# A change to a kernel

A Trainium2 kernel in Tile. Each change is traced through the code before it is run; then its result is given, and at the end why.

## The inputs

From the reference program:

~~~python
D_MODEL = 1024
BATCH = 1
SEQ = 2048
DEPTH = 1
CONV_WIDTH = D_MODEL // 2
CONV_K = 3
RWKV_WIDTH = D_MODEL - CONV_WIDTH
HEAD_SIZE = 64
RWKV_HEADS = RWKV_WIDTH // HEAD_SIZE
D_DECAY_LORA = 64
D_AAA_LORA = 64
D_GATE_LORA = 128
D_FF = -(-8 * D_MODEL // (3 * 256)) * 256
N_MOD = 6
DEEPNORM_ALPHA = (2.0 * DEPTH) ** 0.25
DEEPNORM_BETA = (8.0 * DEPTH) ** -0.25
LN_EPS = 1e-5
GN_EPS = 64e-5
N_CONV_COLS = 3 * CONV_WIDTH
N_SHIFT_COLS = 3 * RWKV_WIDTH + D_DECAY_LORA + D_AAA_LORA + D_GATE_LORA
N_IN_COLS = N_CONV_COLS + N_SHIFT_COLS
kernel_name = "hymba_conv_rwkv7_deepnorm_adaln"
_drawn_inputs = setup_inputs
def setup_inputs(seed: int = 0) -> dict:
    key = jax.random.key(seed)
    ks = jax.random.split(key, 24)
    def nrm(k, shape, scale):
        return jax.random.normal(k, shape, jnp.float32) * scale
    L, D = DEPTH, D_MODEL
    return {
        "x": nrm(ks[0], (BATCH, SEQ, D), 1.0),
        "c": nrm(ks[1], (BATCH, D), 1.0),
        "w_mod": nrm(ks[2], (L, D, N_MOD * D), 0.1 * D ** -0.5),
        "b_mod": nrm(ks[3], (L, N_MOD * D), 0.02),
        "w_in": nrm(ks[4], (L, D, N_IN_COLS), D ** -0.5),
        "conv_w": nrm(ks[5], (L, CONV_K, CONV_WIDTH), CONV_K ** -0.5),
        "mu_shift": jax.random.uniform(ks[6], (L, N_SHIFT_COLS), jnp.float32),
        "w0": jax.random.uniform(ks[7], (L, RWKV_WIDTH), jnp.float32, -5.0, -1.0),
        "w_decay_up": nrm(ks[8], (L, D_DECAY_LORA, RWKV_WIDTH), 0.1 * D_DECAY_LORA ** -0.5),
        "a0": nrm(ks[9], (L, RWKV_WIDTH), 0.1),
        "a_up": nrm(ks[10], (L, D_AAA_LORA, RWKV_WIDTH), 0.1 * D_AAA_LORA ** -0.5),
        "g_up": nrm(ks[11], (L, D_GATE_LORA, RWKV_WIDTH), D_GATE_LORA ** -0.5),
        "k_k": 0.85 + nrm(ks[12], (L, RWKV_WIDTH), 0.02),
        "k_a": 1.0 + nrm(ks[13], (L, RWKV_WIDTH), 0.02),
        "r_k": nrm(ks[14], (L, RWKV_HEADS, HEAD_SIZE), 0.1),
        "lnx_g": 1.0 + nrm(ks[15], (L, RWKV_WIDTH), 0.02),
        "lnx_b": nrm(ks[16], (L, RWKV_WIDTH), 0.02),
        "w_out": nrm(ks[17], (L, D, D), DEEPNORM_BETA * D ** -0.5),
        "ln1_g": 1.0 + nrm(ks[18], (L, D), 0.02),
        "ln1_b": nrm(ks[19], (L, D), 0.02),
        "w_ffn_in": nrm(ks[20], (L, D, 2 * D_FF), D ** -0.5),
        "w_ffn_out": nrm(ks[21], (L, D_FF, D), DEEPNORM_BETA * D_FF ** -0.5),
        "ln2_g": 1.0 + nrm(ks[22], (L, D), 0.02),
        "ln2_b": nrm(ks[23], (L, D), 0.02),
    }
def setup_inputs(seed=0):
    import zlib
    import numpy as np
    out = dict(_drawn_inputs(seed))
    spreads = {}
    factors = {'w_decay_up': 8.0,
     'a0': 7.069,
     'a_up': 7.212,
     'k_k': 32.986,
     'k_a': 8.0,
     'lnx_g': 23.344,
     'lnx_b': 24.348,
     'ln1_g': 2.793,
     'ln1_b': 2.72,
     'ln2_g': 7.95,
     'ln2_b': 8.219}
    for name, (base, spread) in spreads.items():
        noise = np.random.default_rng([zlib.crc32(name.encode()), seed]).standard_normal(out[name].shape)
        drawn = base * np.exp(spread * noise) if base else spread * noise
        out[name] = __import__('jax').numpy.asarray(drawn.astype(out[name].dtype))
    for name, factor in factors.items():
        out[name] = (out[name] * factor).astype(out[name].dtype)
    return out
~~~

## The kernel

This version passes the check below. Parts that the changes do not touch are left out, as marked.

~~~python
import math
from contextlib import ExitStack
import concourse.bass as bass
import concourse.tile as tile
from concourse import mybir
from concourse._compat import with_exitstack
F32 = mybir.dt.float32
F32R = mybir.dt.float32r
AF = mybir.ActivationFunctionType
ALU = mybir.AluOpType
AX = mybir.AxisListType
PSUM = bass.MemoryType.PSUM
DRAM = bass.MemoryType.DRAM
P = 128
D = 1024
KT = D // P
S = 2048
DFF = 2816
FT = DFF // P
NQ = 4
QT = S // NQ
# ... lines 22 to 27 stand in the diff
KAPPA = 0.5 * math.exp(-0.5)
V_W0, V_A0, V_KK, V_KA, V_RK, V_LG, V_LB = 0, 4, 8, 12, 16, 20, 24
V_MU = 28
V_CW = 42
V_LN1G, V_LN1B = 54, 62
V_BMOD = 70
NV = 118
K_ID, K_BLK, K_MASK, K_ONE, K_RST = 0, 128, 256, 512, 640
NK = 1152
@with_exitstack
def kernel_body(
# ... lines 39 to 55 left out
    dbg=None,
):
    nc = tc.nc
    act, dve, pool, pe = nc.scalar, nc.vector, nc.gpsimd, nc.tensor
    load = nc.sync.dma_start
# ... lines 61 to 70 stand in the diff
    load(out=cs, in_=cT)
    kst = const.tile([P, NK], F32, name="kst")
    load(out=kst, in_=cst)
    ident = kst[:, K_ID:K_ID + P]
    blk = kst[:, K_BLK:K_BLK + P]
    mask = kst[:, K_MASK:K_MASK + 2 * P]
    ones = kst[:, K_ONE:K_ONE + P]
    rst = kst[:, K_RST:K_RST + QT]
    nhalf = const.tile([P, 16], F32, name="nhalf")
    dve.memset(nhalf, -0.5)
    pmod = const.tile([P, 48], F32, name="pmod")
    s_c = const.tile([P, KT], F32, name="s_c")
    th_c = const.tile([P, KT], F32, name="th_c")
    act.activation(th_c, cs, AF.Tanh, scale=0.5)
    dve.scalar_tensor_tensor(out=s_c, in0=th_c, scalar=1.0, in1=cs, op0=ALU.add, op1=ALU.mult)
# ... lines 86 to 104 stand in the diff
            dve.tensor_tensor(out=pmod[:, j * 8:j * 8 + 8], in0=ps[:, :KT],
                              in1=vecs[:, V_BMOD + j * 8:V_BMOD + j * 8 + 8], op=ALU.add)
        else:
            for n in range(2):
# ... lines 109 to 117 stand in the diff
    def mm3(ps, lh, ll, rh, rl, start, stop):
# ... lines 119 to 133 stand in the diff
        hvec = rw.tile([P, 24], F32, name="hvec")
        w0h, a0h, kkh, nkk, kah, omka = (hvec[:, 4 * i:4 * i + 4] for i in range(6))
        dve.tensor_scalar(w0h, vecs[:, V_W0:V_W0 + 4], 0.5, None, ALU.mult)
        dve.tensor_scalar(a0h, vecs[:, V_A0:V_A0 + 4], 0.5, None, ALU.mult)
        dve.tensor_scalar(kkh, vecs[:, V_KK:V_KK + 4], 0.5, None, ALU.mult)
        dve.tensor_scalar(nkk, vecs[:, V_KK:V_KK + 4], -1.0, None, ALU.mult)
# ... lines 140 to 154 stand in the diff
        dve.memset(carry, 0.0)
        zcar = rw.tile([P, 4, 2], F32, name="zcar")
        dve.memset(zcar, 0.0)
        Sst = [rw.tile([P, C], F32, name=f"Sst{i}") for i in range(NHP)]
        for i in range(NHP):
            pool.memset(Sst[i], 0.0)
        Az = rw.tile([P, NC_Q, 2, C], F32, name="Az")
        pool.memset(Az, 0.0)
        Rzs = [rw.tile([P, NC_Q, 2, C], F32, name=f"Rz{i}") for i in range(2)]
        for i in range(2):
            pool.memset(Rzs[i], 0.0)
# ... lines 166 to 187 stand in the diff
            a = t2k("A", "A", 2)
            act.activation(a, ps, AF.Identity, scale=omu[:, i:i + 1])
            m = mu[:, i:i + 1]
            dve.scalar_tensor_tensor(out=o[:, 1:QT], in0=ps[:, 0:QT - 1], scalar=m, in1=a[:, 1:QT],
                                     op0=ALU.mult, op1=ALU.add)
            dve.scalar_tensor_tensor(out=o[:, 0:1], in0=carry[:, i:i + 1], scalar=m, in1=a[:, 0:1],
                                     op0=ALU.mult, op1=ALU.add)
            act.copy(out=carry[:, i:i + 1], in_=ps[:, QT - 1:QT])
        def c3(ap):
            return ap.rearrange("p (c t) -> p c t", t=C)
# ... lines 198 to 206 stand in the diff
            shifted(ps_v, 8 + hp, v)
            pool.tensor_copy(vx[:, QT:QT + C], vx[:, 0:C])
            cols = slice(hp * P, (hp + 1) * P)
            psz = mm_tile("z" + u)
            mm3(psz, uph[0:64, cols], upl[0:64, cols], th[0:64, :], tl[0:64, :], True, True)
# ... lines 212 to 218 stand in the diff
            act.activation(Pc[:, :, 1:C + 1], c3(cum), AF.Exp, scale=-KAPPA)
            Pi = t2k("Pi", "Pi" + u)
            act.activation(Pi, cum, AF.Exp, scale=KAPPA)
            psa = mm_tile("a" + u)
            mm3(psa, uph[64:128, cols], upl[64:128, cols], th[64:128, :], tl[64:128, :], True, True)
# ... lines 224 to 231 left out
            pss = psum.tile([P, NC_Q], F32, tag="rb", name="ss" + u, bufs=2)
# ... lines 233 to 248 left out
            for h, eng in ((0, dve), (1, pool)):
                hr = slice(h * 64, h * 64 + 64)
                b0 = C * h
                k0 = C - b0
                eng.tensor_tensor(out=BK[hr, :, b0:b0 + C], in0=c3(kP[hr]), in1=c3(nb[hr]), op=ALU.mult)
# ... lines 254 to 262 stand in the diff
            VU = rw.tile([P, 2, NC_Q + 1, C], F32, tag="VU", name="VU" + u, bufs=1)
            for c4 in range(NC_Q // 4):
                ps = psum.tile([P, 4, P], F32, tag="rb", name=f"pv{u}_{c4}", bufs=2)
                for ci in range(4):
                    c = 4 * c4 + ci
# ... lines 268 to 275 stand in the diff
            for c2 in range(NC_Q // 2):
                ps = psum.tile([P, 2, 2, 2, C], F32, tag="rb", name=f"sc{u}_{c2}", bufs=2)
                for ci in range(2):
                    c = 2 * c2 + ci
                    for i, z in enumerate((Az, Rz)):
                        pe.matmul(ps[:, ci, i].rearrange("p h t -> p (h t)"), BK[:, c, :],
                                  z[:, c].rearrange("p h t -> p (h t)"), start=True, stop=True)
                dve.tensor_tensor(
# ... lines 284 to 290 stand in the diff
                                   in1=rn2[hr].unsqueeze(2).to_broadcast([64, NC_Q, C]), op=ALU.mult)
            for h in range(2):
                hr = slice(h * 64, h * 64 + 64)
                act.copy(out=ST[hr, :, 0, h, :], in_=Az[hr, :, h, :])
# ... lines 295 to 298 left out
                ps = psum.tile([P, 4, P], F32, tag="rb", name=f"bt{u}_{c4}", bufs=2)
# ... lines 300 to 305 left out
            for b in range(4):
                p0 = b * 32
                t0 = (b % 2) * 32
# ... lines 309 to 315 left out
            pr = rw.tile([P, 256], F32, tag="pr", name="pr" + u, bufs=1)
# ... lines 317 to 322 left out
            load(out=Gd.rearrange("b c (j r) t -> r (b c) j t", r=4), in_=G)
            for b in range(4):
                p0 = b * 32
                t0 = (b % 2) * 32
                load(out=Gf[p0:p0 + 32, :, t0:t0 + 32], in_=Gd[b].rearrange("c j t -> j c t"))
# ... lines 328 to 334 stand in the diff
                    pe.matmul(psq[p0 + 32:p0 + 64, c, :], Np[p0:p0 + 32, c, 32:64], GT[p0:p0 + 32, c, :],
                              start=True, stop=True)
# ... lines 337 to 343 stand in the diff
                    pe.matmul(psg[p0:p0 + 32, c, :], Q[p0 + 32:p0 + 64, c, :], Gf[p0 + 32:p0 + 64, c, 32:64],
                              start=True, stop=True)
            for h in range(2):
                p0 = h * 64
                act.copy(out=Gf[p0:p0 + 32, :, 32:64], in_=psg[p0:p0 + 32])
            for h in range(2):
                hr = slice(h * 64, h * 64 + 64)
# ... lines 351 to 362 stand in the diff
                dve.tensor_scalar(VU[0:64, 0, slot(0, c), :], psU[0:64, :], rn2[0:64, c:c + 1], None, ALU.mult)
                act.activation(VU[64:128, 1, c, :], psU[64:128, :], AF.Identity, scale=rn2[64:128, c:c + 1])
                SP = rw.tile([P, C], F32, tag="SP", name=f"sp{u}_{c}", bufs=2)
# ... lines 366 to 372 stand in the diff
                if c < NC_Q - 1:
                    for h in range(2):
                        hr = slice(h * 64, h * 64 + 64)
                        dve.scalar_tensor_tensor(out=VS[hr, h, c + 1, :], in0=psS[hr, :], scalar=Pc[hr, c, C:C + 1],
                                                 in1=SP[hr, :], op0=ALU.mult, op1=ALU.add)
# ... lines 378 to 380 left out
                t0 = (c % 2) * 64
                for h in range(2):
                    hr = slice(h * 64, h * 64 + 64)
                    yo = psY[t0:t0 + 64, c // 2, h, :]
# ... lines 385 to 387 left out
            ms = rw.tile([P, NC_Q], F32, tag="ms", name="ms" + u, bufs=2)
            dve.tensor_reduce(out=ms, in_=y8, axis=AX.X, op=ALU.add)
            pool.tensor_scalar(ms, ms, -1.0 / C, None, ALU.mult)
            yc = rw.tile([P, NC_Q, C], F32, tag="yc", name="yc" + u, bufs=1)
            dve.tensor_tensor(out=yc, in0=y8, in1=ms.unsqueeze(2).to_broadcast([P, NC_Q, C]), op=ALU.add)
            ysq = rw.tile([P, NC_Q, C], F32, tag="yo", name="ysq" + u, bufs=1)
            act.activation(ysq, yc, AF.Square)
            vs = rw.tile([P, NC_Q], F32, tag="vs", name="vs" + u, bufs=2)
            dve.tensor_reduce(out=vs, in_=ysq, axis=AX.X, op=ALU.add)
# ... lines 397 to 403 stand in the diff
            act.activation(yo, psT.rearrange("p c t -> p (c t)"), AF.Identity, scale=vecs[:, V_LG + hp:V_LG + hp + 1],
                           bias=vecs[:, V_LB + hp:V_LB + hp + 1])
            pool.tensor_tensor(out=yo, in0=yo, in1=bv, op=ALU.add)
            psG = psum.tile([P, 512], F32, tag="y", name="g" + u, bufs=1)
# ... lines 408 to 420 stand in the diff
            pool.tensor_copy(zcar[:, g, :], z[:, QT:QT + 2])
            w = [vecs[:, V_CW + 4 * j + g:V_CW + 4 * j + g + 1] for j in range(3)]
            t = t2k("cg", f"zc{q}_{g}")
# ... lines 424 to 619 stand in the diff
        return np.ascontiguousarray(a)
    inp = {k: np.asarray(v) for k, v in inp.items()}
    col = lambda a: a.reshape(-1, P).T
    vec = np.concatenate(
# ... lines 624 to 641 left out
    b_mod = inp["b_mod"][0].reshape(6, D)
    w_in = inp["w_in"][0]
    return dict(
        xT=c(inp["x"][0].T).reshape(KT, P, S),
        x=c(inp["x"][0]),
        cT=c(col(inp["c"][0])),
        wmod=c(inp["w_mod"][0].reshape(KT, P, 6, D).transpose(2, 0, 1, 3)),
        vec=c(vec),
# ... lines 650 to 659 stand in the diff
_OUTS = [((1, S, D), "float32")]
def kernel(**inputs):
# ... lines 662 to 668 left out
    for name, a in _arrays(inputs).items():
        arrays[f"in_{name}_dram"] = a
        args.append(nc.dram_tensor(f"in_{name}_dram", a.shape, _mybir.dt.from_np(a.dtype), kind="ExternalInput").ap())
# ... lines 672 to 678 stand in the diff
    return got[0]
~~~

## The check

Each version is built for the chip and then run in the instruction-level simulator with its race detector on. The run must end, and the outputs must be finite and agree with the reference within bounds. A version can fail by a data race, a semaphore race, a deadlock, NaN or inf, wrong values, a read of memory that it has not written, or a refusal by the build. The simulator fills memory that was never written with NaN and refuses most reads of bytes that still belong to an earlier tile. Tile gives a tile its slot at its first write; tiles of one tag take their slots in the order in which the code first writes them, while other ready work may be reordered; a deadlock over slots is found when the kernel is built.

## Change 1, to the kernel above

~~~diff
--- before.py
+++ after.py
@@ -22,6 +22,15 @@
 C = 64
 NC_Q = QT // C
 NHP = 4
+HB = 17
+HT = 1024
+FB = 2
+ORDER = (
+    ("u0", "u1", "c0", "c1", "m2", "u2", "u3", "c2", "c3", "m3", "m4"),
+    ("u0", "u1", "c0", "c1", "m5", "u2", "u3", "c2", "c3", "o0"),
+    ("u0", "u1", "c0", "c1", "u2", "u3", "c2", "c3", "o1"),
+    ("u0", "u1", "c0", "u2", "u3", "c1", "c2", "c3", "o2"),
+)
 ALPHA = 2.0 ** 0.25
 LN_EPS = 1e-5
 GN_EPS = 64e-5
@@ -61,10 +70,10 @@
     const = ctx.enter_context(tc.tile_pool(name="const", bufs=1))
     dram = ctx.enter_context(tc.tile_pool(name="dram", bufs=1, space=DRAM))
     psum = ctx.enter_context(tc.tile_pool(name="psum", bufs=1, space=PSUM))
-    yT = dram.tile([S // P, P, KT, P], F32, name="yT")
+    yT = dram.tile([KT, P, S], F32, name="yT")
     h2d = dram.tile([KT, P, S], F32, name="h2d")
-    r1d = dram.tile([S, D], F32, name="r1d")
-    gtd = dram.tile([2, D], F32, name="gtd")
+    xhd = dram.tile([S, D], F32, name="xhd")
+    gtd = dram.tile([D], F32, name="gtd")
     vecs = const.tile([P, NV], F32, name="vecs")
     load(out=vecs, in_=vec)
     cs = const.tile([P, KT], F32, name="cs")
@@ -86,19 +95,19 @@
     dve.tensor_scalar(s_c, s_c, 0.5, None, ALU.mult)
     def mm_tile(name):
         return psum.tile([P, 512], F32, tag="mm", name=name, bufs=3)
-    def mod_block(j, wpool, apool, row=None):
+    def mod_block(j, wpool, apool, row=False):
         acc = apool.tile([P, D], F32, tag="Ns", name=f"macc{j}", bufs=1)
         for kt in range(KT):
             for n in range(2):
                 ns = slice(n * 512, (n + 1) * 512)
-                w = wpool.tile([P, 512], F32, tag="raw", name=f"wm{j}_{kt}_{n}", bufs=4)
+                w = apool.tile([P, 512], F32, tag="wm", name=f"wm{j}_{kt}_{n}", bufs=2)
                 load(out=w, in_=wmod[j, kt, :, ns])
                 if kt == 0:
                     dve.tensor_scalar(acc[:, ns], w, s_c[:, 0:1], None, ALU.mult)
                 else:
                     dve.scalar_tensor_tensor(out=acc[:, ns], in0=w, scalar=s_c[:, kt:kt + 1], in1=acc[:, ns],
                                              op0=ALU.mult, op1=ALU.add)
-        if row is None:
+        if not row:
             ps = mm_tile(f"psm{j}")
             for n in range(KT):
                 pe.matmul(ps[:, n:n + 1], acc[:, n * P:(n + 1) * P], ones[:, 0:1], start=True, stop=True)
@@ -109,9 +118,9 @@
                 ps = mm_tile(f"psm{j}_{n}")
                 pe.matmul(ps, ones, acc[:, n * 512:(n + 1) * 512], start=True, stop=True)
                 br = apool.tile([1, 512], F32, tag="xr", name=f"br{j}_{n}", bufs=2)
-                load(out=br, in_=rows[4 + row, n * 512:(n + 1) * 512].unsqueeze(0))
+                load(out=br, in_=rows[4, n * 512:(n + 1) * 512].unsqueeze(0))
                 dve.scalar_tensor_tensor(out=br, in0=ps[0:1, :], scalar=1.0, in1=br, op0=ALU.add, op1=ALU.add)
-                load(out=gtd[row, n * 512:(n + 1) * 512].unsqueeze(0), in_=br)
+                load(out=gtd[n * 512:(n + 1) * 512].unsqueeze(0), in_=br)
     def split(hi, lo, raw, lo_eng=None):
         act.copy(out=hi, in_=raw)
         (lo_eng or pool).tensor_sub(lo, raw, hi)
@@ -119,15 +128,85 @@
         pe.matmul(ps, lh, rh, start=start, stop=False)
         pe.matmul(ps, lh, rl, start=False, stop=False)
         pe.matmul(ps, ll, rh, start=False, stop=stop)
+    wp = ctx.enter_context(tc.tile_pool(name="wp", bufs=1))
+    hp_ = ctx.enter_context(tc.tile_pool(name="hp", bufs=1))
+    lnp = ctx.enter_context(tc.tile_pool(name="lnp", bufs=1))
+    s2 = const.tile([P, 8], F32, name="s2")
+    b2 = const.tile([P, 8], F32, name="b2")
+    def f512(tag, name, bufs, dt=F32):
+        return wp.tile([P, 512], dt, tag=tag, name=name, bufs=bufs)
+    def half_weight(src, name):
+        raw = f512("raw", "r" + name, 3)
+        load(out=raw, in_=src)
+        wh = f512("wh", "h" + name, 4, F32R)
+        wl = f512("wl", "l" + name, 4, F32R)
+        split(wh, wl, raw)
+        return wh, wl
+    def dense(w, name, mov):
+        ps = mm_tile("d" + name)
+        for h in range(2):
+            wh, wl = half_weight(w[:, 4 * h:4 * h + 4, :].rearrange("p k c -> p (k c)"), f"{name}_{h}")
+            for k in range(4):
+                kk, ks = 4 * h + k, slice(k * P, (k + 1) * P)
+                mm3(ps, wh[:, ks], wl[:, ks], mov[kk][0], mov[kk][1], kk == 0, kk == KT - 1)
+        return ps
+    def hpair(name):
+        return [hp_.tile([P, QT], F32R, tag="hT", name=name + x, bufs=HB) for x in "hl"]
+    def norm_stats(z, u):
+        st = lnp.tile([P, 2, 6], F32, tag="st", name="st" + u, bufs=2)
+        for n in range(2):
+            dve.bn_stats(out=st[:, n, :], in_=z[:, n * 512:(n + 1) * 512])
+        mv = lnp.tile([P, 2], F32, tag="mv", name="mv" + u, bufs=2)
+        dve.bn_aggr(out=mv, in_=st)
+        rs = lnp.tile([P, 2], F32, tag="rs", name="rs" + u, bufs=2)
+        pool.tensor_scalar(rs[:, 0:1], mv[:, 1:2], LN_EPS, None, ALU.add)
+        pool.tensor_tensor(out=rs[:, 0:1], in0=rs[:, 0:1], in1=nhalf[:, 0:1], op=ALU.pow)
+        dve.scalar_tensor_tensor(out=rs[:, 1:2], in0=mv[:, 0:1], scalar=-1.0, in1=rs[:, 0:1],
+                                 op0=ALU.mult, op1=ALU.mult)
+        return rs
+    def out_proj(q):
+        qs = slice(q * QT, (q + 1) * QT)
+        ys = []
+        for k in range(KT):
+            raw = lnp.tile([P, QT], F32, tag="xr", name=f"yr{q}_{k}", bufs=2)
+            load(out=raw, in_=yT[k, :, qs])
+            hi, lo = hpair(f"y{q}_{k}")
+            split(hi, lo, raw, dve)
+            ys.append((hi, lo))
+        xz = lnp.tile([P, 4, D], F32, tag="xz", name=f"xz{q}", bufs=1)
+        load(out=xz, in_=x[qs, :].rearrange("(a p) d -> p a d", p=P))
+        for n in range(KT):
+            ps = dense(wout[n], f"o{q}_{n}", ys)
+            mt = lnp.tile([P, QT], F32, tag="mt", name=f"mt{q}_{n}", bufs=2)
+            act.activation(mt, ps, AF.Identity, scale=gt1p[:, n:n + 1])
+            pst = psum.tile([P, 4, P], F32, tag="rb", name=f"mtt{q}_{n}", bufs=2)
+            for a in range(4):
+                pe.transpose(pst[:, a, :], mt[:, a * P:(a + 1) * P], ident)
+            xs = xz[:, :, n * P:(n + 1) * P]
+            dve.scalar_tensor_tensor(out=xs, in0=xs, scalar=ALPHA, in1=pst, op0=ALU.mult, op1=ALU.add)
+        for a in range(4):
+            z = xz[:, a, :]
+            rs = norm_stats(z, f"a{q}_{a}")
+            act.activation(z, z, AF.Identity, scale=rs[:, 0:1], bias=rs[:, 1:2])
+            t0 = q * QT + a * P
+            load(out=xhd[t0:t0 + P, :], in_=z)
+            hb = lnp.tile([P, KT, P], F32, tag="hb", name=f"hb{q}_{a}", bufs=1)
+            for n in range(2):
+                ps = psum.tile([P, 4, P], F32, tag="rb", name=f"ht{q}_{a}_{n}", bufs=2)
+                for i in range(4):
+                    k = 4 * n + i
+                    pe.transpose(ps[:, i, :], z[:, k * P:(k + 1) * P], ident)
+                for i in range(4):
+                    k = 4 * n + i
+                    act.activation(hb[:, k, :], ps[:, i, :], AF.Identity, scale=s2[:, k:k + 1], bias=b2[:, k:k + 1])
+            load(out=h2d[:, :, t0:t0 + P].rearrange("k p t -> p k t"), in_=hb)
     with ExitStack() as ph1:
-        wp = ph1.enter_context(tc.tile_pool(name="wp1", bufs=1))
-        hp_ = ph1.enter_context(tc.tile_pool(name="hp1", bufs=1))
         rw = ph1.enter_context(tc.tile_pool(name="rw", bufs=1))
         dsc = ph1.enter_context(tc.tile_pool(name="dsc", bufs=1, space=DRAM))
         mod_block(1, wp, rw)
         mod_block(0, wp, rw)
         dve.tensor_scalar(pmod[:, 8:16], pmod[:, 8:16], 1.0, None, ALU.add)
-        sh1, sc1p = pmod[:, 0:8], pmod[:, 8:16]
+        sh1, sc1p, gt1p, sh2, sc2 = (pmod[:, 8 * i:8 * i + 8] for i in range(5))
         omu = rw.tile([P, 14], F32, name="omu")
         dve.tensor_scalar(omu, vecs[:, V_MU:V_MU + 14], -1.0, 1.0, ALU.mult, ALU.add)
         mu = vecs[:, V_MU:V_MU + 14]
@@ -140,15 +219,12 @@
         dve.tensor_scalar(kah, vecs[:, V_KA:V_KA + 4], 0.5, None, ALU.mult)
         dve.tensor_scalar(omka, vecs[:, V_KA:V_KA + 4], -0.5, 1.0, ALU.mult, ALU.add)
         k_k = vecs[:, V_KK:V_KK + 4]
-        blkrk = rw.tile([P, 4, P], F32, name="blkrk")
-        for hp in range(NHP):
-            dve.tensor_scalar(blkrk[:, hp, :], blk, vecs[:, V_RK + hp:V_RK + hp + 1], None, ALU.mult)
         uph = rw.tile([P, 512], F32R, name="uph")
         upl = rw.tile([P, 512], F32R, name="upl")
         guh = rw.tile([P, 512], F32R, name="guh")
         gul = rw.tile([P, 512], F32R, name="gul")
         for hi, lo, src in ((uph, upl, wup), (guh, gul, gup)):
-            raw = wp.tile([P, 512], F32, tag="raw", name="upraw", bufs=4)
+            raw = f512("raw", "upraw", 3)
             load(out=raw, in_=src)
             split(hi, lo, raw)
         carry = rw.tile([P, 14], F32, name="carry")
@@ -166,22 +242,6 @@
         Gfs = [rw.tile([P, NC_Q, C], F32, name=f"Gf{i}") for i in range(2)]
         for i in range(2):
             pool.memset(Gfs[i], 0.0)
-        def weight(i, q, h):
-            ks = slice(4 * h, 4 * h + 4)
-            raw = wp.tile([P, 4, P], F32, tag="raw", name=f"wr{q}_{i}_{h}", bufs=4)
-            load(out=raw, in_=win[i, :, ks, :])
-            wh = wp.tile([P, 4, P], F32R, tag="wh", name=f"wh{q}_{i}_{h}", bufs=4)
-            wl = wp.tile([P, 4, P], F32R, tag="wl", name=f"wl{q}_{i}_{h}", bufs=4)
-            split(wh, wl, raw)
-            return wh, wl
-        def dense(i, q, hT):
-            ps = mm_tile(f"d{q}_{i}")
-            for h in range(2):
-                wh, wl = weight(i, q, h)
-                for k in range(4):
-                    kk = 4 * h + k
-                    mm3(ps, wh[:, k, :], wl[:, k, :], hT[kk][0], hT[kk][1], kk == 0, kk == KT - 1)
-            return ps
         def t2k(tag, name, bufs=1, dt=F32):
             return rw.tile([P, QT], dt, tag=tag, name=name, bufs=bufs)
         def shifted(ps, i, o):
@@ -198,9 +258,9 @@
         def unit(q, hp, ps_r, ps_k, ps_v, lo):
             u = f"{q}_{hp}"
             th, tl, sgh, sgl = lo
-            r = t2k("r", "r" + u, 2)
+            r = t2k("r", "r" + u, 1)
             shifted(ps_r, hp, r)
-            kx = t2k("k", "k" + u, 2)
+            kx = t2k("k", "k" + u, 1)
             shifted(ps_k, 4 + hp, kx)
             vx = rw.tile([P, QT + C], F32, tag="v", name="v" + u, bufs=1)
             v = vx[:, 0:QT]
@@ -212,7 +272,7 @@
             tz = t2k("tz", "tz" + u)
             act.activation(tz, psz, AF.Tanh, bias=w0h[:, hp:hp + 1], scale=0.5)
             dve.tensor_scalar(tz, tz, 1.0, None, ALU.add)
-            cum = t2k("cum", "cum" + u)
+            cum = tz
             dve.tensor_tensor_scan(cum, rst, tz, 0.0, op0=ALU.mult, op1=ALU.add)
             Pc = rw.tile([P, NC_Q, C + 1], F32, tag="Pc", name="Pc" + u, bufs=2)
             pool.memset(Pc[:, :, 0:1], 1.0)
@@ -254,9 +314,10 @@
                 eng.tensor_tensor(out=BK[hr, :, k0:k0 + C], in0=c3(kP[hr]), in1=c3(mk[hr]), op=ALU.mult)
             rk = t2k("sq", "rk" + u)
             pool.tensor_tensor(out=rk, in0=kx, in1=mk, op=ALU.mult)
-            pool.tensor_tensor(out=rk, in0=rk, in1=r, op=ALU.mult)
+            dve.scalar_tensor_tensor(out=rk, in0=rk, scalar=vecs[:, V_RK + hp:V_RK + hp + 1], in1=r,
+                                     op0=ALU.mult, op1=ALU.mult)
             psb = mm_tile("b" + u)
-            pe.matmul(psb, blkrk[:, hp, :], rk, start=True, stop=True)
+            pe.matmul(psb, blk, rk, start=True, stop=True)
             bv = t2k("bv", "bv" + u, 2)
             dve.tensor_tensor(out=bv, in0=psb, in1=v, op=ALU.mult)
             VS = rw.tile([P, 2, NC_Q + 1, C], F32, tag="VS", name="VS" + u, bufs=2)
@@ -268,8 +329,8 @@
                     pe.transpose(ps[:, ci, :], vx[:, c * C:c * C + P], ident)
                 act.copy(out=VS[64:128, 0, 4 * c4 + 1:4 * c4 + 5], in_=ps[64:128, :, 0:C])
                 act.copy(out=VS[0:64, 1, 4 * c4:4 * c4 + 4], in_=ps[0:64, :, C:2 * C])
-            pool.tensor_copy(VU[64:128, 0, 1:9], VS[64:128, 0, 1:9])
-            pool.tensor_copy(VU[0:64, 1, 0:8], VS[0:64, 1, 0:8])
+            act.copy(out=VU[64:128, 0, 1:9], in_=VS[64:128, 0, 1:9])
+            act.copy(out=VU[0:64, 1, 0:8], in_=VS[0:64, 1, 0:8])
             def slot(h, c):
                 return NC_Q if h == 0 and c == 0 else c
             ST = rw.tile([P, NC_Q, 2, 2, C], F32, tag="ST", name="ST" + u, bufs=2)
@@ -284,7 +345,7 @@
                     out=ST[:, 2 * c2:2 * c2 + 2].rearrange("p c i h t -> p c (i h t)"),
                     in0=ps.rearrange("p c i h t -> p c (i h t)"),
                     in1=mask.unsqueeze(1).to_broadcast([P, 2, 2 * P]), op=ALU.mult)
-            Np = rw.tile([P, NC_Q, C], F32, tag="Np", name="Np" + u, bufs=2)
+            Np = rw.tile([P, NC_Q, C], F32, tag="Np", name="Np" + u, bufs=1)
             for h in range(2):
                 hr = slice(h * 64, h * 64 + 64)
                 dve.tensor_tensor(out=Np[hr], in0=ST[hr, :, 0, h, :],
@@ -328,7 +389,7 @@
             GT = rw.tile([P, NC_Q, 32], F32, tag="G", name="GT" + u, bufs=1)
             dve.transpose(out=GT, in_=Gf[:, :, 0:32])
             Q = rw.tile([P, NC_Q, 32], F32, tag="pr", name="Q" + u, bufs=1)
-            psq = psum.tile([P, NC_Q, 32], F32, tag="rb", name="pq" + u, bufs=2)
+            psq = psum.tile([P, NC_Q, 32], F32, tag=f"ch{hp % 2}", name="pq" + u, bufs=1)
             for c in range(NC_Q):
                 for h in range(2):
                     p0 = h * 64
@@ -337,7 +398,7 @@
             for h in range(2):
                 p0 = h * 64
                 act.copy(out=Q[p0 + 32:p0 + 64], in_=psq[p0 + 32:p0 + 64])
-            psg = psum.tile([P, NC_Q, 32], F32, tag="rb", name="pg" + u, bufs=2)
+            psg = psum.tile([P, NC_Q, 32], F32, tag=f"ch{hp % 2}", name="pg" + u, bufs=1)
             for c in range(NC_Q):
                 for h in range(2):
                     p0 = h * 64
@@ -351,12 +412,12 @@
                 pool.tensor_copy(VS[hr, h, slot(h, 0), :], Sst[hp][hr])
             psY = psum.tile([P, NC_Q // 2, 2, C], F32, tag="y", name="y" + u, bufs=1)
             for c in range(NC_Q):
-                psX = psum.tile([P, C], F32, tag="ch", name=f"x{u}_{c}", bufs=2)
+                psX = psum.tile([P, C], F32, tag=f"ch{hp % 2}", name=f"x{u}_{c}", bufs=1)
                 for h in range(2):
                     pe.matmul(psX[h * 64:h * 64 + 64, :], ST[:, c, 0, h, :], VS[:, h, slot(h, c), :], start=True, stop=True)
                 Xs = rw.tile([P, C], F32, tag="Xs", name=f"xs{u}_{c}", bufs=2)
                 dve.tensor_copy(Xs, psX)
-                psU = psum.tile([P, C], F32, tag="ch", name=f"u{u}_{c}", bufs=2)
+                psU = psum.tile([P, C], F32, tag=f"ch{hp % 2}", name=f"u{u}_{c}", bufs=1)
                 for h in range(2):
                     hr = slice(h * 64, h * 64 + 64)
                     pe.matmul(psU[hr, :], Gf[hr, c, :], Xs[hr, :], start=True, stop=True)
@@ -366,7 +427,7 @@
                 for h in range(2):
                     hr = slice(h * 64, h * 64 + 64)
                     act.activation(SP[hr, :], VS[hr, h, slot(h, c), :], AF.Identity, scale=Pc[hr, c, C:C + 1])
-                psS = psum.tile([P, C], F32, tag="ch", name=f"s{u}_{c}", bufs=2)
+                psS = psum.tile([P, C], F32, tag=f"ch{hp % 2}", name=f"s{u}_{c}", bufs=1)
                 for h in range(2):
                     hr = slice(h * 64, h * 64 + 64)
                     pe.matmul(psS[hr, :], BTs[c // 4][:, c % 4, hr], VU[:, h, slot(h, c), :], start=True, stop=True)
@@ -397,7 +458,7 @@
             pool.tensor_scalar(vs, vs, 1.0 / C, GN_EPS, ALU.mult, ALU.add)
             pool.tensor_tensor(out=vs, in0=vs, in1=nhalf[:, 0:NC_Q], op=ALU.pow)
             pool.tensor_tensor(out=yc, in0=yc, in1=vs.unsqueeze(2).to_broadcast([P, NC_Q, C]), op=ALU.mult)
-            psT = psum.tile([P, 4, P], F32, tag="rb", name="pt" + u, bufs=2)
+            psT = psum.tile([P, 4, P], F32, tag="y", name="pt" + u, bufs=1)
             for i in range(4):
                 pe.transpose(psT[:, i, :], yc[:, 2 * i:2 * i + 2, :].rearrange("p h d -> p (h d)"), ident)
             yo = t2k("yo", "yo" + u)
@@ -408,13 +469,12 @@
             mm3(psG, guh[:, cols], gul[:, cols], sgh, sgl, True, True)
             yg = t2k("yc", "yg" + u)
             dve.tensor_tensor(out=yg, in0=yo, in1=psG, op=ALU.mult)
-            load(out=yT[4 * q:4 * q + 4, :, 4 + hp, :].rearrange("a p t -> p a t"),
-                 in_=yg.rearrange("p (a t) -> p a t", t=P))
+            load(out=yT[4 + hp, :, q * QT:(q + 1) * QT], in_=yg)
         def conv(q, g, hT):
-            psc = dense(4 + g, q, hT)
+            psc = dense(win[4 + g], f"{q}_{4 + g}", hT)
             cg = t2k("cg", f"cg{q}_{g}")
             act.copy(out=cg, in_=psc)
-            psu = dense(8 + g, q, hT)
+            psu = dense(win[8 + g], f"{q}_{8 + g}", hT)
             z = rw.tile([P, QT + 2], F32, tag="z", name=f"z{q}_{g}", bufs=1)
             pool.tensor_copy(z[:, 0:2], zcar[:, g, :])
             dve.tensor_tensor(out=z[:, 2:QT + 2], in0=cg, in1=psu, op=ALU.mult)
@@ -424,196 +484,147 @@
             act.activation(t, z[:, 0:QT], AF.Identity, scale=w[0])
             dve.scalar_tensor_tensor(out=t, in0=z[:, 1:QT + 1], scalar=w[1], in1=t, op0=ALU.mult, op1=ALU.add)
             dve.scalar_tensor_tensor(out=t, in0=z[:, 2:QT + 2], scalar=w[2], in1=t, op0=ALU.mult, op1=ALU.add)
-            psb = dense(g, q, hT)
+            psb = dense(win[g], f"{q}_{g}", hT)
             dve.tensor_tensor(out=t, in0=t, in1=psb, op=ALU.mult)
-            load(out=yT[4 * q:4 * q + 4, :, g, :].rearrange("a p t -> p a t"),
-                 in_=t.rearrange("p (a t) -> p a t", t=P))
+            load(out=yT[g, :, q * QT:(q + 1) * QT], in_=t)
         for q in range(NQ):
             qs = slice(q * QT, (q + 1) * QT)
             hT = []
             for k in range(KT):
-                xr = t2k("xr", f"xr{q}_{k}", 2)
+                xr = lnp.tile([P, QT], F32, tag="xr", name=f"xr{q}_{k}", bufs=2)
                 load(out=xr, in_=xT[k, :, qs])
-                hh = hp_.tile([P, QT], F32R, tag="hT", name=f"hh{q}_{k}", bufs=17)
-                hl = hp_.tile([P, QT], F32R, tag="hT", name=f"hl{q}_{k}", bufs=17)
+                hh, hl = hpair(f"h{q}_{k}")
                 act.activation(hh, xr, AF.Identity, scale=sc1p[:, k:k + 1], bias=sh1[:, k:k + 1])
                 dve.tensor_scalar(xr, xr, sc1p[:, k:k + 1], sh1[:, k:k + 1], ALU.mult, ALU.add)
                 dve.tensor_sub(hl, xr, hh)
                 hT.append((hh, hl))
-            ps = dense(24, q, hT)
-            t1 = t2k("yo", f"lr{q}")
-            shifted(ps, 12, t1)
-            act.activation(t1[0:64], t1[0:64], AF.Tanh)
-            th = t2k("th", f"th{q}", 1, F32R)
-            tl = t2k("tl", f"tl{q}", 1, F32R)
-            split(th, tl, t1, dve)
-            ps = dense(25, q, hT)
-            t1 = t2k("yc", f"lg{q}")
-            shifted(ps, 13, t1)
-            act.activation(t1, t1, AF.Tanh, scale=0.5)
-            dve.tensor_scalar(t1, t1, 0.5, 0.5, ALU.mult, ALU.add)
-            sgh = t2k("sgh", f"sgh{q}", 1, F32R)
-            sgl = t2k("sgl", f"sgl{q}", 1, F32R)
-            split(sgh, sgl, t1, dve)
-            for hp in range(NHP):
-                pr_ = dense(12 + hp, q, hT)
-                pk_ = dense(16 + hp, q, hT)
-                pv_ = dense(20 + hp, q, hT)
-                unit(q, hp, pr_, pk_, pv_, (th, tl, sgh, sgl))
-                conv(q, hp, hT)
-                if q == 1:
-                    j = (2, 3, 4, 5)[hp]
-                    mod_block(j, wp, rw, row={2: 0, 5: 1}.get(j))
-    if dbg is not None:
-        load(out=dbg, in_=yT)
-    sh2, sc2 = pmod[:, 24:32], pmod[:, 32:40]
-    s2 = const.tile([P, 8], F32, name="s2")
-    b2 = const.tile([P, 8], F32, name="b2")
-    dve.scalar_tensor_tensor(out=s2, in0=sc2, scalar=1.0, in1=vecs[:, V_LN1G:V_LN1G + 8], op0=ALU.add, op1=ALU.mult)
-    dve.scalar_tensor_tensor(out=b2, in0=sc2, scalar=1.0, in1=vecs[:, V_LN1B:V_LN1B + 8], op0=ALU.add, op1=ALU.mult)
-    dve.tensor_tensor(out=b2, in0=b2, in1=sh2, op=ALU.add)
-    def norm_stats(pl, z, u):
-        st = pl.tile([P, 2, 6], F32, tag="st", name="st" + u, bufs=2)
-        for n in range(2):
-            dve.bn_stats(out=st[:, n, :], in_=z[:, n * 512:(n + 1) * 512])
-        mv = pl.tile([P, 2], F32, tag="mv", name="mv" + u, bufs=2)
-        dve.bn_aggr(out=mv, in_=st)
-        rs = pl.tile([P, 2], F32, tag="rs", name="rs" + u, bufs=2)
-        pool.tensor_scalar(rs[:, 0:1], mv[:, 1:2], LN_EPS, None, ALU.add)
-        pool.tensor_tensor(out=rs[:, 0:1], in0=rs[:, 0:1], in1=nhalf[:, 0:1], op=ALU.pow)
-        dve.scalar_tensor_tensor(out=rs[:, 1:2], in0=mv[:, 0:1], scalar=-1.0, in1=rs[:, 0:1],
-                                 op0=ALU.mult, op1=ALU.mult)
-        return rs
+            def low_rank():
+                ps = dense(win[24], f"{q}_24", hT)
+                t1 = t2k("r", f"lr{q}")
+                shifted(ps, 12, t1)
+                act.activation(t1[0:64], t1[0:64], AF.Tanh)
+                th = t2k("th", f"th{q}", 1, F32R)
+                tl = t2k("tl", f"tl{q}", 1, F32R)
+                split(th, tl, t1, dve)
+                ps = dense(win[25], f"{q}_25", hT)
+                t1 = t2k("r", f"lg{q}")
+                shifted(ps, 13, t1)
+                act.activation(t1, t1, AF.Tanh, scale=0.5)
+                dve.tensor_scalar(t1, t1, 0.5, 0.5, ALU.mult, ALU.add)
+                sgh = t2k("sgh", f"sgh{q}", 1, F32R)
+                sgl = t2k("sgl", f"sgl{q}", 1, F32R)
+                split(sgh, sgl, t1, dve)
+                return th, tl, sgh, sgl
+            lo = low_rank()
+            def rkv(hp):
+                ps = [dense(win[12 + 4 * i + hp], f"{q}_{12 + 4 * i + hp}", hT) for i in range(3)]
+                unit(q, hp, *ps, lo)
+            for step in ORDER[q]:
+                kind, i = step[0], int(step[1])
+                if kind == "u":
+                    rkv(i)
+                elif kind == "c":
+                    conv(q, i, hT)
+                elif kind == "m":
+                    mod_block(i, wp, rw, row=i == 5)
+                    if i == 2:
+                        dve.tensor_scalar(gt1p, gt1p, 1.0, None, ALU.add)
+                    elif i == 4:
+                        dve.scalar_tensor_tensor(out=s2, in0=sc2, scalar=1.0, in1=vecs[:, V_LN1G:V_LN1G + 8],
+                                                 op0=ALU.add, op1=ALU.mult)
+                        dve.scalar_tensor_tensor(out=b2, in0=sc2, scalar=1.0, in1=vecs[:, V_LN1B:V_LN1B + 8],
+                                                 op0=ALU.add, op1=ALU.mult)
+                        dve.tensor_tensor(out=b2, in0=b2, in1=sh2, op=ALU.add)
+                else:
+                    out_proj(i)
     with ExitStack() as ph2:
-        wp = ph2.enter_context(tc.tile_pool(name="wp2", bufs=1))
-        wk = ph2.enter_context(tc.tile_pool(name="wk2", bufs=2))
-        gt1 = wp.tile([P, D], F32, name="gt1")
-        load(out=gt1, in_=gtd[0].partition_broadcast(P))
-        ag = wp.tile([P, D], F32, name="ag")
-        ab = wp.tile([P, D], F32, name="ab")
-        for j, t in ((0, ag), (1, ab)):
-            load(out=t, in_=rows[j].partition_broadcast(P))
-            pool.tensor_scalar(t, t, ALPHA, None, ALU.mult)
-        wo = []
-        for k in range(KT):
-            raw = wp.tile([P, D], F32, tag="raw", name=f"wo{k}", bufs=3)
-            load(out=raw, in_=wout[k])
-            wh = wp.tile([P, D], F32R, name=f"woh{k}")
-            wl = wp.tile([P, D], F32R, name=f"wol{k}")
-            split(wh, wl, raw)
-            wo.append((wh, wl))
-        for t in range(S // P):
-            u = f"a{t}"
-            yr = wk.tile([P, KT, P], F32, tag="yr", name="yr" + u, bufs=2)
-            load(out=yr, in_=yT[t])
-            yh = wk.tile([P, KT, P], F32R, tag="yh", name="yh" + u, bufs=2)
-            yl = wk.tile([P, KT, P], F32R, tag="yl", name="yl" + u, bufs=2)
-            split(yh, yl, yr)
-            xr = wk.tile([P, D], F32, tag="x", name="x" + u, bufs=2)
-            load(out=xr, in_=x[t * P:(t + 1) * P, :])
-            z = wk.tile([P, D], F32, tag="z", name="z" + u, bufs=2)
-            for n in range(2):
-                ns = slice(n * 512, (n + 1) * 512)
-                ps = mm_tile(f"o{u}_{n}")
-                for k in range(KT):
-                    mm3(ps, yh[:, k, :], yl[:, k, :], wo[k][0][:, ns], wo[k][1][:, ns], k == 0, k == KT - 1)
-                dve.tensor_tensor(out=z[:, ns], in0=ps, in1=gt1[:, ns], op=ALU.mult)
-            dve.scalar_tensor_tensor(out=z, in0=xr, scalar=ALPHA, in1=z, op0=ALU.mult, op1=ALU.add)
-            rs = norm_stats(wk, z, u)
-            act.activation(z, z, AF.Identity, scale=rs[:, 0:1], bias=rs[:, 1:2])
-            r1 = wk.tile([P, D], F32, tag="r1", name="r1" + u, bufs=2)
-            pool.tensor_tensor(out=r1, in0=z, in1=ag, op=ALU.mult)
-            dve.tensor_tensor(out=r1, in0=r1, in1=ab, op=ALU.add)
-            load(out=r1d[t * P:(t + 1) * P, :], in_=r1)
-            hb = wk.tile([P, KT, P], F32, tag="hb", name="hb" + u, bufs=2)
-            for n in range(2):
-                ps = psum.tile([P, 4, P], F32, tag="rb", name=f"ht{u}_{n}", bufs=2)
-                for i in range(4):
-                    k = 4 * n + i
-                    pe.transpose(ps[:, i, :], z[:, k * P:(k + 1) * P], ident)
-                for i in range(4):
-                    k = 4 * n + i
-                    act.activation(hb[:, k, :], ps[:, i, :], AF.Identity, scale=s2[:, k:k + 1], bias=b2[:, k:k + 1])
-            load(out=h2d[:, :, t * P:(t + 1) * P].rearrange("k p t -> p k t"), in_=hb)
-    HT = 1024
-    FB = 2
-    with ExitStack() as ph3:
-        wp = ph3.enter_context(tc.tile_pool(name="wp3", bufs=1))
-        wk = ph3.enter_context(tc.tile_pool(name="wk3", bufs=2))
-        gt2 = wp.tile([P, D], F32, name="gt2")
-        load(out=gt2, in_=gtd[1].partition_broadcast(P))
-        g2 = wp.tile([P, D], F32, name="g2")
-        load(out=g2, in_=rows[2].partition_broadcast(P))
-        b2r = wp.tile([P, D], F32, name="b2r")
-        load(out=b2r, in_=rows[3].partition_broadcast(P))
-        def weight3(src, name):
-            raw = wp.tile([P, D], F32, tag="raw", name="r" + name, bufs=3)
-            load(out=raw, in_=src)
-            wh = wp.tile([P, D], F32R, tag="wh", name="h" + name, bufs=4)
-            wl = wp.tile([P, D], F32R, tag="wl", name="l" + name, bufs=4)
-            split(wh, wl, raw)
-            return wh, wl
+        fp = ph2.enter_context(tc.tile_pool(name="fp", bufs=1))
+        out_proj(NQ - 1)
+        rws = lnp.tile([P, 4, D], F32, tag="xz", name="rws", bufs=1)
+        gt2, ag, ab, g2 = (rws[:, i, :] for i in range(4))
+        b2r = lnp.tile([P, D], F32, tag="hb", name="b2r", bufs=1)
+        load(out=gt2, in_=gtd.partition_broadcast(P))
+        for i, t in enumerate((ag, ab, g2, b2r)):
+            load(out=t, in_=rows[i].partition_broadcast(P))
+        pool.tensor_scalar(rws[:, 1:3, :], rws[:, 1:3, :], ALPHA, None, ALU.mult)
         for half in range(S // HT):
             h2 = []
             for k in range(KT):
-                raw = wp.tile([P, D], F32, tag="raw", name=f"h2r{half}_{k}", bufs=3)
-                load(out=raw, in_=h2d[k, :, half * HT:(half + 1) * HT])
-                hh = wk.tile([P, HT], F32R, tag="h2", name=f"h2h{half}_{k}", bufs=16)
-                hl = wk.tile([P, HT], F32R, tag="h2", name=f"h2l{half}_{k}", bufs=16)
-                split(hh, hl, raw, dve)
-                h2.append((hh, hl))
-            acc = [wk.tile([P, D], F32, tag="acc", name=f"acc{half}_{t}", bufs=8) for t in range(HT // P)]
+                pr = []
+                for n in range(HT // 512):
+                    t0 = half * HT + n * 512
+                    raw = lnp.tile([P, 512], F32, tag="xr", name=f"h2r{half}_{k}_{n}", bufs=2)
+                    load(out=raw, in_=h2d[k, :, t0:t0 + 512])
+                    hh = fp.tile([P, 512], F32R, tag="h2", name=f"h2h{half}_{k}_{n}", bufs=32)
+                    hl = fp.tile([P, 512], F32R, tag="h2", name=f"h2l{half}_{k}_{n}", bufs=32)
+                    split(hh, hl, raw, dve)
+                    pr.append((hh, hl))
+                h2.append(pr)
+            acc = []
+            for t in range(HT // P):
+                a = fp.tile([P, D], F32, tag="acc", name=f"acc{half}_{t}", bufs=8)
+                t0 = half * HT + t * P
+                load(out=a, in_=xhd[t0:t0 + P, :])
+                pool.tensor_tensor(out=a, in0=a, in1=ag, op=ALU.mult)
+                pool.tensor_tensor(out=a, in0=a, in1=ab, op=ALU.add)
+                acc.append(a)
             for fb in range(FT // FB):
                 fs = {}
                 for fi in range(FB):
                     ff = fb * FB + fi
-                    u = f"{half}_{ff}"
-                    wg = weight3(wfi[ff].rearrange("p k c -> p (k c)"), "g" + u)
-                    wu = weight3(wfi[FT + ff].rearrange("p k c -> p (k c)"), "u" + u)
-                    for n in range(HT // 512):
-                        ns = slice(n * 512, (n + 1) * 512)
-                        psg = mm_tile(f"pg{u}_{n}")
-                        psu = mm_tile(f"pu{u}_{n}")
-                        for ps, w in ((psg, wg), (psu, wu)):
+                    pss = {}
+                    for gu in range(2):
+                        w = [half_weight(wfi[gu * FT + ff][:, 4 * h:4 * h + 4, :].rearrange("p k c -> p (k c)"),
+                                         f"f{half}_{ff}_{gu}_{h}") for h in range(2)]
+                        for n in range(HT // 512):
+                            ps = mm_tile(f"f{half}_{ff}_{gu}_{n}")
                             for k in range(KT):
-                                ks = slice(k * P, (k + 1) * P)
-                                mm3(ps, w[0][:, ks], w[1][:, ks], h2[k][0][:, ns], h2[k][1][:, ns],
-                                    k == 0, k == KT - 1)
-                        th = wk.tile([P, 512], F32, tag="th", name=f"th{u}_{n}", bufs=2)
-                        act.activation(th, psg, AF.Tanh, scale=0.5)
-                        gg = wk.tile([P, 512], F32, tag="gg", name=f"gg{u}_{n}", bufs=2)
-                        dve.scalar_tensor_tensor(out=gg, in0=th, scalar=1.0, in1=psg, op0=ALU.add, op1=ALU.mult)
-                        dve.scalar_tensor_tensor(out=gg, in0=gg, scalar=0.5, in1=psu, op0=ALU.mult, op1=ALU.mult)
-                        fh = wk.tile([P, 512], F32R, tag="f", name=f"fh{u}_{n}", bufs=8)
-                        fl = wk.tile([P, 512], F32R, tag="f", name=f"fl{u}_{n}", bufs=8)
-                        split(fh, fl, gg, dve)
-                        fs[fi, n] = (fh, fl)
-                wo = [weight3(wfo[fb * FB + fi], f"o{half}_{fb}_{fi}") for fi in range(FB)]
+                                ks = slice(k % 4 * P, (k % 4 + 1) * P)
+                                wh, wl = w[k // 4]
+                                mm3(ps, wh[:, ks], wl[:, ks], h2[k][n][0], h2[k][n][1], k == 0, k == KT - 1)
+                            if gu == 0:
+                                th = fp.tile([P, 512], F32, tag="th", name=f"th{half}_{ff}_{n}", bufs=2)
+                                act.activation(th, ps, AF.Tanh, scale=0.5)
+                                gg = fp.tile([P, 512], F32, tag="gg", name=f"gg{half}_{ff}_{n}", bufs=2)
+                                dve.scalar_tensor_tensor(out=gg, in0=th, scalar=1.0, in1=ps,
+                                                         op0=ALU.add, op1=ALU.mult)
+                                pss[n] = gg
+                            else:
+                                gg = pss[n]
+                                dve.scalar_tensor_tensor(out=gg, in0=gg, scalar=0.5, in1=ps,
+                                                         op0=ALU.mult, op1=ALU.mult)
+                                fh, fl = hpair(f"f{half}_{ff}_{n}")
+                                split(fh, fl, gg, dve)
+                                fs[fi, n] = (fh, fl)
+                wo = {}
+                for fi in range(FB):
+                    for m in range(2):
+                        nm = f"o{half}_{fb}_{fi}_{m}"
+                        raw = f512("raw", "r" + nm, 3)
+                        load(out=raw, in_=wfo[fb * FB + fi, :, m * 512:(m + 1) * 512])
+                        pool.tensor_tensor(out=raw, in0=raw, in1=gt2[:, m * 512:(m + 1) * 512], op=ALU.mult)
+                        wh = fp.tile([P, 512], F32R, tag="oh", name="h" + nm, bufs=4)
+                        wl = fp.tile([P, 512], F32R, tag="ol", name="l" + nm, bufs=4)
+                        split(wh, wl, raw)
+                        wo[fi, m] = (wh, wl)
                 for t in range(HT // P):
                     n, tt = t // 4, slice((t % 4) * P, (t % 4 + 1) * P)
                     for m in range(2):
                         ms = slice(m * 512, (m + 1) * 512)
-                        ps = psum.tile([P, 512], F32, tag="ch", name=f"fo{half}_{fb}_{t}_{m}", bufs=2)
+                        ps = psum.tile([P, 512], F32, tag=("rb", "rb", "ch0", "ch1")[(2 * t + m) % 4],
+                                       name=f"fo{half}_{fb}_{t}_{m}", bufs=(2, 2, 1, 1)[(2 * t + m) % 4])
                         for fi in range(FB):
-                            mm3(ps, fs[fi, n][0][:, tt], fs[fi, n][1][:, tt], wo[fi][0][:, ms], wo[fi][1][:, ms],
+                            mm3(ps, fs[fi, n][0][:, tt], fs[fi, n][1][:, tt], wo[fi, m][0], wo[fi, m][1],
                                 fi == 0, fi == FB - 1)
-                        if fb == 0:
-                            act.copy(out=acc[t][:, ms], in_=ps)
-                        else:
-                            dve.tensor_tensor(out=acc[t][:, ms], in0=ps, in1=acc[t][:, ms], op=ALU.add)
+                        dve.tensor_tensor(out=acc[t][:, ms], in0=ps, in1=acc[t][:, ms], op=ALU.add)
             for t in range(HT // P):
-                tg = half * (HT // P) + t
-                u = f"b{tg}"
-                r1 = wk.tile([P, D], F32, tag="r1", name="r1" + u, bufs=2)
-                load(out=r1, in_=r1d[tg * P:(tg + 1) * P, :])
-                z = wk.tile([P, D], F32, tag="z", name="z" + u, bufs=2)
-                pool.tensor_tensor(out=z, in0=acc[t], in1=gt2, op=ALU.mult)
-                dve.tensor_tensor(out=z, in0=z, in1=r1, op=ALU.add)
-                rs = norm_stats(wk, z, u)
+                z = acc[t]
+                t0 = half * HT + t * P
+                rs = norm_stats(z, f"b{half}_{t}")
                 act.activation(z, z, AF.Identity, scale=rs[:, 0:1], bias=rs[:, 1:2])
-                pool.tensor_tensor(out=z, in0=z, in1=g2, op=ALU.mult)
-                dve.tensor_tensor(out=z, in0=z, in1=b2r, op=ALU.add)
-                load(out=out[0, tg * P:(tg + 1) * P, :], in_=z)
+                dve.tensor_tensor(out=z, in0=z, in1=g2, op=ALU.mult)
+                pool.tensor_tensor(out=z, in0=z, in1=b2r, op=ALU.add)
+                load(out=out[0, t0:t0 + P, :], in_=z)
 def _arrays(inp):
     import numpy as np
     def c(a):
@@ -650,10 +661,10 @@
         win=c(w_in.reshape(KT, P, -1, P).transpose(2, 1, 0, 3)),
         wup=c(np.concatenate([inp["w_decay_up"][0], inp["a_up"][0]], axis=0)),
         gup=c(inp["g_up"][0]),
-        wout=c(inp["w_out"][0].reshape(KT, P, D)),
+        wout=c(inp["w_out"][0].reshape(KT, P, KT, P).transpose(2, 1, 0, 3)),
         wfi=c(inp["w_ffn_in"][0].reshape(KT, P, 2 * FT, P).transpose(2, 1, 0, 3)),
         wfo=c(inp["w_ffn_out"][0].reshape(FT, P, D)),
-        rows=c(np.stack([inp["ln1_g"][0], inp["ln1_b"][0], inp["ln2_g"][0], inp["ln2_b"][0], b_mod[2], b_mod[5]])),
+        rows=c(np.stack([inp["ln1_g"][0], inp["ln1_b"][0], inp["ln2_g"][0], inp["ln2_b"][0], b_mod[5]])),
         cst=cst,
         ginit=ginit,
     )
@@ -672,7 +683,7 @@
     for i, (shape, dtype) in enumerate(_OUTS):
         dt = _mybir.dt.from_np(_np.dtype(dtype))
         args.append(nc.dram_tensor(f"out_{i}_dram", shape, dt, kind="ExternalOutput").ap())
-    with _tile.TileContext(nc) as tc:
+    with _tile.TileContext(nc, schedule_with_timeline_sim=True) as tc:
         kernel_body(tc, *args)
     r = _run(nc, [arrays], core_ids=[0])
     got = tuple(r.results[0][f"out_{i}_dram"] for i in range(len(_OUTS)))
~~~

### Trace

1. Hunks in order.
- Constants HB=17, HT=1024, FB=2 and ORDER are added.
- DRAM tiles: yT becomes [KT,P,S], xhd replaces r1d, gtd becomes [D].
- mod_block: the weight tile moves to tag "wm" in apool (2 bufs), and row becomes a flag.
- Pools wp, hp_ and lnp are opened on `ctx`; half_weight, dense, hpair, norm_stats and out_proj are added.
- blkrk is dropped, upraw uses f512, and the old weight/dense are removed.
- r and k go to 1 buf; `cum = tz`; rk takes the r_k scalar; the VU copies move to act; Np goes to 1 buf.
- psq, psg, psX, psU and psS use tag ch0 or ch1 with 1 buf; psT uses tag "y".
- conv and unit store into the new yT; the q loop follows ORDER.
- Phases 2 and 3 become ph2 with pool fp; the host wout and rows layouts change; schedule_with_timeline_sim=True is passed.

2. PSUM banks. Tags are mm 3, rb 2, y 1, ch0 1, ch1 1, which is 8. psq is 8*32*4 = 1024 B and pst is 4*128*4 = 2048 B, each within one bank. The Trainium skill's PSUM page gives 8 banks of 2 KiB, so PSUM is full but fits.

3. Does a single ch buffer deadlock? For hp=0, psq is written and copied into Q, then psg is written and copied into Gf. At c=0, psX goes to Xs by `dve.tensor_copy(Xs, psX)` before psU; psU goes to VU before psS; psS goes to VS[c+1] before the next psX. The middle trip c=4 is the same. The state read for c=7 lies in left-out lines, so that trip rests on them. Nothing printed needs two of these tiles together.

4. Tag "y": y8, the source of yc, is a view of psY (its line is left out). No cycle is visible.

5. `cum = tz`: the scan reads rst[i], tz[i] and writes tz[i], element on element. Both visible readers, Pc and Pi, come after it. The Vector page's overlap warning is about partial overlap in 2x_2P on single-source ops; here the overlap is exact and there are two tensor inputs. Closed, except for any left-out later use of tag "tz".

6. Does out_proj starve the 17 hT slots? The q loop holds 16 tiles. out_proj asks for 16 more, but "o0", "o1" and "o2" are the last entries of rows 1, 2 and 3, after every dense of that q. The first pair therefore waits only on matmuls already issued. `out_proj(NQ - 1)` follows the loop. In the FFN, fs holds 2*2*2 = 8 tiles of 17. Closed.

7. Does out_proj(0) read anything unwritten? Rows 0 and 1 of ORDER hold u0..u3 and c0..c3, so all eight k rows of yT for q=0 are stored. gt1p is written by m2 and incremented there; m3 and m4 come before the s2/b2 lines, in q=0. m5 in q=1 stores gtd before ph2 loads it. Row 3, "u0 u1 c0 u2 u3 c1 c2 c3", is also complete.

8. Values in out_proj. Host wout becomes [n, p, k, c], so wout[n][:, k, :] is rows k*128+p by columns n*128+c. ps is output channel by token; gt1p scales per channel; four transposes give token by channel. xz[:, a, :] is token a*128+p. ALPHA*x + pst matches the old z. The ST op has one PSUM input, which the PSUM page allows.

9. Values in the FFN. acc starts as ALPHA*(z*g+b), since rws[:, 1:3] is scaled by ALPHA. gt2 multiplies wfo columns, equal to scaling the sum. `b_mod[5]` is rows[4], matching the load. Each wout or wfi half covers four k blocks, and `w[k // 4]` with k % 4 picks the block. Each n runs its own full start/stop chain. Correct.

10. The r_k factor moved from blk rows to rk partitions: blk^T(diag(rk) * v) is the same sum. Correct.

11. fo tiles. (2t+m)%4 gives rb, rb, ch0, ch1. Each is read by the dve add into acc. wh/wl at 4 bufs hold two for the current gu; oh/ol hold four for one fb. gg holds n=0 and n=1 in 2 bufs. No deadlock visible.

12. SBUF in ph2, in bytes, because wp, hp_ and lnp now stay open on ctx while fp is open.
- const: 472 + 32 + 4608 + 64 + 192 + 32 + 32 + 32 + 32 = 5496 before padding.
- wp: raw 3, wh 4, wl 4 at 2048 = 22528.
- hp: 17*2048 = 34816.
- lnp: xr 4096, xz 4*1024*4 = 16384, mt 4096, hb 4096, st 96, mv 16, rs 16 = 28800 before padding.
- Together: 91640.
- fp: h2 32*2048 = 65536, acc 8*4096 = 32768, th 4096, gg 4096, oh 8192, ol 8192 = 122880.
- Total: 214520.

The Trainium skill's SBUF page puts the usable partition at 224 - 16 = about 208 KiB, which is 212992. The total is over by 1528 bytes. No tag can be left out: h2 is written with bufs=32, and hT is used by hpair in both out_proj(3) and fs. rws and b2r already share the xz and hb slots.

13. Is the old layout a counterexample? Old phase 3: gt2, g2, b2r 12 KiB; raw 12; wh and wl 32; h2 64; acc 32; th and gg 8; f 16; r1 and z 16. That is 192 KiB plus const, about 197.4 KiB, which fits. It says nothing about 209.5.

14. Phase 1. The visible rw tiles now sum to 114872: persistent tiles 25840, tagged tiles 89032. `br` keeps tag "xr" in rw at 4096, and wm adds 4096. With 91640 that is 206512, leaving about 6480 for tiles such as BK, BTs, mk and nb, whose tags are left out. BK alone is 8*128*4 = 4096 if it has its own tag. The total cannot be formed, but the growth is 20608 over the same visible sum before (185904), so this phase is also near or past the limit.

15. The construction of `nc` is left out; a smaller DMA scratch there would raise the limit. All visible DMAs go through nc.sync, which needs no software descriptor ring, but no printed line shrinks the reserve.

16. Weighing. Ordering, slots and values close on the printed lines. The one count that does not close is the SBUF sum of ph2, 1528 bytes above the stated usable size, with phase 1 tight beside it. A pool that does not fit is met at build, before any run. The doubt lies in the exact reserve. The forecast is a refusal for lack of space.

Verdict before the run: the build refuses it (chance of passing: 42 in 100).

### Result

The version was refused by the build.

~~~text
ValueError: Not enough space for pool "rw" with 126.28125 kb per partition, max_allocated=0 in MemoryType.SB. There was 118.21875 kb per partition left
  Pool allocated at kernel.py:204
  line 687, in kernel: kernel_body(tc, *args)
~~~

## Trying a fix

The message gives "rw" a need of 126.28125 KiB against 118.21875 left: 8256 bytes too many. The change opens `wp`, `hp_` and `lnp` on `ctx`; its `lnp` reservation of about 28 KiB remains through both phases, while rw keeps a private two-slot "xr" for `br` and gains two "wm" slots. Step 14 saw this pressure without a total. Step 12's fp needs 122880 bytes, while the same remainder is 121056, so it would be refused next by 1824. A repair must take 8256 from phase 1 and 1824 from phase 2. Returning `w` to the shared "raw" slots and placing `br` in lnp's "xr" likely frees 8192 in rw; a single "mt" slot frees 2048 for both pools.

~~~diff
--- before.py
+++ after.py
@@ -101,5 +101,5 @@
             for n in range(2):
                 ns = slice(n * 512, (n + 1) * 512)
-                w = apool.tile([P, 512], F32, tag="wm", name=f"wm{j}_{kt}_{n}", bufs=2)
+                w = wpool.tile([P, 512], F32, tag="raw", name=f"wm{j}_{kt}_{n}", bufs=3)
                 load(out=w, in_=wmod[j, kt, :, ns])
                 if kt == 0:
@@ -118,5 +118,5 @@
                 ps = mm_tile(f"psm{j}_{n}")
                 pe.matmul(ps, ones, acc[:, n * 512:(n + 1) * 512], start=True, stop=True)
-                br = apool.tile([1, 512], F32, tag="xr", name=f"br{j}_{n}", bufs=2)
+                br = lnp.tile([1, 512], F32, tag="xr", name=f"br{j}_{n}", bufs=2)
                 load(out=br, in_=rows[4, n * 512:(n + 1) * 512].unsqueeze(0))
                 dve.scalar_tensor_tensor(out=br, in0=ps[0:1, :], scalar=1.0, in1=br, op0=ALU.add, op1=ALU.add)
@@ -178,5 +178,5 @@
         for n in range(KT):
             ps = dense(wout[n], f"o{q}_{n}", ys)
-            mt = lnp.tile([P, QT], F32, tag="mt", name=f"mt{q}_{n}", bufs=2)
+            mt = lnp.tile([P, QT], F32, tag="mt", name=f"mt{q}_{n}", bufs=1)
             act.activation(mt, ps, AF.Identity, scale=gt1p[:, n:n + 1])
             pst = psum.tile([P, 4, P], F32, tag="rb", name=f"mtt{q}_{n}", bufs=2)
~~~

rw falls to 121120 bytes against 123104 available, and fp needs 122880 against the same room, a margin of 224. The shared raw, xr and mt slots are each released by work earlier in program order, so no slot cycle appears. The risks are a left-out tile that still keeps "xr" in rw, which would leave rw 2112 bytes too large, and a second fault behind the refusal. Neither outweighs the closed sums. Chance of passing: 77 in 100.

The patched version passed the check.

The pass confirms that both phase pools now fit; the patched version was not run on a chip. The patch cures the fault. That no left-out tile needs "xr" in rw was a guess, and the fit bears it out. It gives up the own "wm" slots and the second "mt" slot. `HB = 16` would free the same 2048 bytes. No hunk was run alone.

## Why change 1 failed

A pool must fit in what is left when it is placed; the message states this rule. Before the change `wp` and `hp_` belonged to the first phase and closed with it, and no `lnp` stood beside `rw`. The same rule decides the second fault, `fp`: pools on `ctx` count against each phase in turn.

On a chip. The build refuses this version, so no program exists and nothing reaches a chip.

The trace in hindsight. Step 12 decided, on a pool other than the one reported; step 14 came close to the real one. Step 16, "The one count that does not close is the SBUF sum of ph2", is false: `rw` did not fit either, and is placed first. Step 12's "over by 1528 bytes" is counted without padding and against the rounded 208 KiB; against the remainder in the message, `fp` is over by 1824. Step 14 rested on left-out tags: 129312 less the visible 114872 puts 14440 bytes there, padding included, against the 6480 it allowed. The result settles step 15's doubt, since no smaller reserve rescued the build. The second fault, `fp`, was never reported by a run; it follows from its printed tiles and the remainder in the message.

To carry over. When a change moves pools from a phase to the outer context, add their bytes to every phase pool opened while they live, starting with the first placed, and check which old tags, such as the one `br` used, still cost space there.
